# A change to a kernel

A Trainium2 kernel in Tile. Each change is traced through the code before it is run; then its result is given, and at the end why.

## The inputs

From the reference program:

~~~python
D_MODEL = 1024
BATCH = 1
SEQ = 512
DEPTH = 2
ATT_HEADS = 8
ATT_HEAD_DIM = 64
ATT_WIDTH = ATT_HEADS * ATT_HEAD_DIM
DILATED_PATTERNS = ((128, 1), (512, 4), (2048, 16))
ATT_BLOCK = 128
ROPE_THETA = 500000.0
ROPE_DIM = ATT_HEAD_DIM // 4
MLSTM_HEADS = 4
MLSTM_HEAD_DIM = 128
MLSTM_WIDTH = MLSTM_HEADS * MLSTM_HEAD_DIM
MLSTM_CHUNK = 64
CONV_WIDTH = 4
FORGET_BIAS = 3.0
D_FF = 4 * D_MODEL
NORM_EPS = 1e-6
COL_AQ = 0
COL_AK = COL_AQ + ATT_WIDTH
COL_AV = COL_AK + ATT_WIDTH
COL_MQ = COL_AV + ATT_WIDTH
COL_MK = COL_MQ + MLSTM_WIDTH
COL_MV = COL_MK + MLSTM_WIDTH
COL_MO = COL_MV + MLSTM_WIDTH
COL_MI = COL_MO + MLSTM_WIDTH
COL_MF = COL_MI + MLSTM_HEADS
COL_GA = COL_MF + MLSTM_HEADS
COL_GB = COL_GA + D_MODEL
D_IN = COL_GB + D_MODEL
GRID_W = 64
CTX_LEN = 256
N_MIXERS = 4
Q_BLOCK = 128
ROPE_BASE = 10000.0
EPS = 1e-6
F32 = jnp.float32
MLA_HEADS = 16
MLA_Q_RANK = 384
MLA_KV_RANK = 256
MLA_NOPE = 64
MLA_ROPE = 32
MLA_V = 64
MLA_WIDTH = MLA_HEADS * MLA_V
def setup_inputs(seed=0):
    out = dict(first_inputs(seed))
    for name, value in second_inputs(seed + 1).items():
        if name != "x":
            out[name + "_2"] = value
    return out
def setup_inputs(seed=0):
    import zlib
    import numpy as np
    out = dict(_drawn_inputs(seed))
    spreads = {}
    factors = {'conv_b': 5.617,
     'mlstm_norm_w': 2.667,
     'ada_b_2': 2.739,
     'mla_q_norm_2': 8.0,
     'mla_w_uq_2': 3.212,
     'mla_kv_norm_2': 8.0,
     'gla_b_gf_2': 6.236,
     'gla_b_gb_2': 7.545,
     'gla_o_norm_2': 5.84}
    for name, (base, spread) in spreads.items():
        noise = np.random.default_rng([zlib.crc32(name.encode()), seed]).standard_normal(out[name].shape)
        drawn = base * np.exp(spread * noise) if base else spread * noise
        out[name] = __import__('jax').numpy.asarray(drawn.astype(out[name].dtype))
    for name, factor in factors.items():
        out[name] = (out[name] * factor).astype(out[name].dtype)
    return out
~~~

## The kernel

This version passes the check below. Parts that the changes do not touch are left out, as marked.

~~~python
import itertools
import math
from contextlib import ExitStack
import numpy as np
import concourse.bass as bass
import concourse.tile as tile
from concourse import mybir
F32 = mybir.dt.float32
F32R = mybir.dt.float32r
I32 = mybir.dt.int32
U32 = mybir.dt.uint32
AF = mybir.ActivationFunctionType
OP = mybir.AluOpType
AX = mybir.AxisListType
PSUM = bass.MemoryType.PSUM
D = 1024
S = 512
EPS = 1e-6
NEG = -1.0e30
C_AQ, C_AK, C_AV, C_MQ, C_MK, C_MV, C_MO = (512 * i for i in range(7))
C_MI = 3584
C_GA, C_GB = 3592, 4616
def _tall(w, c0, n=128):
    k = w.shape[0] // 128
    return w[:, c0:c0 + n].reshape(k, 128, n).transpose(1, 0, 2).reshape(128, k * n)
def _wide(w, k0, c0, n=512):
    return w[k0 * 128:(k0 + 2) * 128, c0:c0 + n].reshape(2, 128, n).transpose(1, 0, 2).reshape(128, 2 * n)
def _cols(v):
    return v.reshape(-1, 128).T
# ... lines 30 to 49 left out
def pack_cols(a, l):
    b = a["b_in"][l]
    cw = a["conv_w"][l].reshape(4, 8, 128).transpose(2, 0, 1).reshape(128, 32)
    return np.ascontiguousarray(np.concatenate([
        _cols(b[C_MQ:C_MV]), cw, _cols(a["conv_b"][l]), _cols(b[C_MO:C_MI]),
        _cols(b[C_GA:C_GB]), _cols(b[C_GB:]), _cols(a["mlstm_norm_w"][l]),
        np.pad(b[C_MI:C_GA], (0, 120))[:, None]], axis=1))
# ... lines 57 to 73 left out
def pack_gla(a):
    w, wo = a["gla_w_in_2"][0], a["gla_w_out_2"][0]
    k, q = ([_tall(w, c + 128 * h) for h in range(4)] for c in (512, 0))
    v, gate, o = ([[_wide(m, 2 * i, c + 512 * b) for i in range(4)] for b in range(2)]
                  for m, c in ((w, 1024), (w, 2048), (wo, 0)))
    u = [_tall(np.tile(w[:, 3072:3104], (1, 4)), 0)] + k + q + v[0] + v[1]
    return _units(u + gate[0] + gate[1] + o[0] + o[1])
def _units(u):
    m = np.zeros((len(u), 128, 1024), np.float32)
    for i, x in enumerate(u):
        m[i, :, :x.shape[1]] = x
    return m
def pack_gates(a):
    g = np.zeros((32, 2, 512), np.float32)
    g[16:32, 0] = a["gla_w_gb_2"][0]
    g[0:16, 1] = a["gla_w_gf_2"][0]
    return np.tile(g.reshape(32, 1024), (4, 1))
def constants():
# ... lines 92 to 115 left out
    c["inv"] = np.tile(inv.astype(np.float32), (128, 1))
# ... lines 117 to 141 left out
def f32(ap):
    return ap.bitcast(F32)
class Prog:
    def __init__(self, tc, A, ctx):
        self.tc, self.nc, self.A, self.ctx = tc, tc.nc, A, ctx
        self.const = self.pool("const", 1)
        self.res = self.pool("res", 1)
        self.raw = self.pool("raw", 2)
        self.spl = self.pool("spl", 4)
        self.sm = self.pool("sm", 4)
        self.mhalf = self.const.tile([128, 4], F32, name="mhalf")
        self.nc.gpsimd.memset(self.mhalf, -0.5)
        self.zero = self.const.tile([128, 1], F32, name="zero")
        self.nc.gpsimd.memset(self.zero, 0.0)
        self.ident = self.load(self.const, "k_ident", [128, 128], "ident")
    def pool(self, name, bufs, stack=None, **kw):
        return (stack or self.ctx).enter_context(self.tc.tile_pool(name=name, bufs=bufs, reuse_waits="tile", **kw))
    def load(self, pool, key, shape, name, dtype=F32, ap=None, **kw):
        t = pool.tile(shape, dtype, name=name, **kw)
        self.nc.sync.dma_start(t, self.A[key] if ap is None else ap)
        return t
    def rows(self, pool, ap, n, name, **kw):
        t = pool.tile([128, n], F32, name=name, **kw)
        self.nc.sync.dma_start(t, bass.AP(tensor=ap.tensor, offset=ap.offset, ap=[[0, 128], [1, n]]))
        return t
    def psum(self, st, **banks):
        self.ps = {k: (self.pool("ps" + k, n, st, space=PSUM), 512 * b) for k, (n, b) in banks.items()}
    def bank(self, k):
        pool, n = self.ps[k]
        return pool.tile([128, n], F32, name=k)
    def bankA(self):
        return self.bank("A")
    def bankS(self):
        return self.bank("S")
    def bankT(self):
        return self.bank("T")
    def bankO(self):
        return self.bank("O")
    def bankB(self):
        return self.bank("B")
    def split(self, hi, lo, src, scale=None):
        nc = self.nc
        if scale is None:
            nc.scalar.activation(hi, src, AF.Copy)
            nc.vector.tensor_tensor(lo, src, f32(hi), op=OP.subtract)
        else:
            nc.scalar.activation(hi, src, AF.Copy, scale=scale)
            nc.vector.scalar_tensor_tensor(lo, src, scale, f32(hi), op0=OP.mult, op1=OP.subtract)
    def stream(self, key):
        units = self.A[key]
        state = {"i": 0}
        def nxt(n=1024):
            i = state["i"]
            state["i"] += 1
            raw = self.raw.tile([128, 1024], F32, name="raw")
            self.nc.sync.dma_start(raw[:, 0:n], units[i][:, 0:n])
            w = self.spl.tile([128, 2, 1024], F32R, name="spl")
            self.split(w[:, 0, 0:n], w[:, 1, 0:n], raw[:, 0:n])
            return w
        nxt.state = state
        return nxt
    def mm3(self, ps, lh, ll, rh, rl, start, stop):
        mm = self.nc.tensor.matmul
        mm(ps, lh, rh, start=start, stop=False)
        mm(ps, lh, rl, start=False, stop=False)
        mm(ps, ll, rh, start=False, stop=stop)
    def rstd(self, ssq, n, name="rstd"):
        nc = self.nc
        w = ssq.shape[1]
        ms = self.sm.tile([128, w], F32, name="ms")
        nc.vector.tensor_scalar(ms, ssq, 1.0 / n, EPS, op0=OP.mult, op1=OP.add)
        r = self.sm.tile([128, w], F32, name=name)
        nc.gpsimd.tensor_tensor(r, ms, self.mhalf[:, 0:w], op=OP.pow)
        return r
    def norm_T(self, xs, wbc, pool, tag, dst, t):
        nc = self.nc
        xn = pool.tile([128, 1024], F32, name="xn", tag=tag)
        ssq = self.sm.tile([128, 1], F32, name="ssq")
# ... lines 220 to 228 left out
def rms(P, dst, x, row, junk):
    ssq = P.sm.tile([128, 1], F32, name="ssq")
    P.nc.scalar.activation(junk, x, AF.Square, accum_out=ssq)
    r = P.rstd(ssq, D)
    P.nc.vector.scalar_tensor_tensor(dst, x, r, row, op0=OP.mult, op1=OP.mult)
def act_of(tiles):
    return lambda k: (tiles[k // 4][:, 0, k % 4], tiles[k // 4][:, 1, k % 4])
def trig_tables(P, ck):
# ... lines 237 to 239 left out
    posf = ck.tile([128, 4], F32, name="posf")
    nc.vector.tensor_copy(posf, pos)
    ang = ck.tile([128, 2, 4, 8], F32, name="ang")
# ... lines 243 to 247 left out
    rn = ck.tile([128, 2, 4, 8], F32, name="rn")
# ... lines 249 to 257 left out
    trig = ck.tile([128, 2, 4, 8], F32, name="trig")
    nc.scalar.activation(trig, ang, AF.Sin)
    return tuple(trig[:, i][:, :, None, :].to_broadcast([128, 4, 8, 8]) for i in range(2))
def first_block(P, xs, mod, pool):
# ... lines 262 to 265 left out
    def big(i, dtype=F32R):
        return (pool if i < 3 else rest).tile([128, 2, 4, 512], dtype, name="big", tag=f"big{i}")
# ... lines 268 to 274 left out
    for l in range(2):
        W = P.stream(f"wl{l}")
# ... lines 277 to 283 left out
        hb = tmp.tile([128, 24], F32, name="hb")
        nc.vector.tensor_scalar(hb, cl[:, 48:72], 0.5, None, op0=OP.mult)
        hb_mo, hb_ga, hb_gb, h_nw = hb[:, 0:4], hb[:, 4:12], hb[:, 12:20], hb[:, 20:24]
        def wide_z(c, evac):
            b = P.rows(one, A["b_in"][l][c:c + 512], 512, "bias")
            us = [W() for _ in range(4)]
            for t in range(4):
                ps = P.bankA()
                wide_acc(P, ps, us, act, t, 8)
                evac(t, ps, b)
        def tall(ps, w, a, ks, n0=0, n1=512, off=0):
            u = w.rearrange("p s (k n) -> p s k n", n=128)
            for i, k in enumerate(ks):
                hi, lo = a(k)
                P.mm3(ps[:, n0:n1], u[:, 0, off + i], u[:, 1, off + i], hi[:, n0:n1], lo[:, n0:n1],
                      i == 0, i == len(ks) - 1)
        qk = big(2, F32)
        av = vp.tile([128, 4, 512], F32, name="av", tag="av")
        for i, (c, dst) in enumerate(((C_AQ, qk[:, 0]), (C_AK, qk[:, 1]), (C_AV, av))):
# ... lines 303 to 305 left out
            if i < 2:
                z = dst.rearrange("p t (h d) -> p t h d", d=64)
                t1, t2 = z[:, :, :, 0:8], z[:, :, :, 8:16]
                ro = one.tile([128, 4, 4, 8, 8], F32, name="ro", tag="q4")
# ... lines 310 to 315 left out
        graw = one.tile([128, 64], F32, name="graw")
        nc.sync.dma_start(graw, A[f"wg{l}"])
        gw = one.tile([128, 2, 8, 8], F32R, name="gw")
# ... lines 319 to 324 left out
        gz = one.tile([8, 512], F32, name="gz", tag="Mr")
# ... lines 326 to 329 left out
        sp = one.tile([128, 512], F32, name="sp", tag="Mb")
# ... lines 331 to 334 left out
        ar = one.tile([128, 2, 512], F32, name="ar", tag="q4")
# ... lines 336 to 338 left out
        Mr = one.tile([128, 512], F32, name="Mr", tag="Mr")
# ... lines 340 to 346 left out
        aT = one.tile([128, 4, 4], F32, name="aT")
        nc.vector.tensor_copy(aT, pcv[0][:, :, :, 0])
        eT = one.tile([128, 4, 4], F32, name="eT")
        nc.scalar.activation(eT, pcv[1][:, :, :, 0], AF.Exp)
        mv = vp.tile([128, 4, 4, 129], F32, name="mv", tag="mv")
        nc.gpsimd.memset(mv[:, :, :, 128], 1.0)
        def put_mv(t, ps, b):
            nc.vector.tensor_tensor(mv[:, t, :, 0:128], ps.rearrange("p (h n) -> p h n", h=4),
                                    b.rearrange("p (h n) -> p h n", h=4), op=OP.add)
# ... lines 356 to 358 left out
        def softmax(hp, t, qT, kT):
            n, w = (t + 1) * 128, max(256, (t + 1) * 128)
            ps = []
            for hh in range(2):
# ... lines 363 to 366 left out
                p = pp.tile([128, 512], F32, name="p")
                mx = P.sm.tile([128, 1], F32, name="mx")
                nc.vector.tensor_tensor_reduce(p[:, 0:n], pss[:, 0:n], dil[:, 512 - n:512], 1.0, NEG, OP.add, OP.max, mx)
                nc.vector.tensor_scalar(mx, mx, -1.0, None, op0=OP.mult)
                sl = P.sm.tile([128, 1], F32, name="sl")
# ... lines 372 to 376 left out
        def weigh(hp, t, ps):
# ... lines 378 to 381 left out
            for p in ps:
# ... lines 383 to 385 left out
                pts.append(tmp.tile([128, 512], F32, name="pt"))
# ... lines 387 to 394 left out
        def attention():
            before = None
            for hp in range(4):
                parts = []
                for i, (name, tag, scale) in enumerate((("qT", "q4", 0.125), ("kT", "k4", None))):
# ... lines 400 to 402 left out
                    parts.append(one.tile([128, 2, 512], F32R, name=name, tag=tag))
# ... lines 404 to 412 left out
        def mlstm():
            for h in range(4):
                mqk = tmp.tile([128, 2, 512], F32, name="mqk", tag="qm")
                for i in range(2):
# ... lines 417 to 419 left out
                    u = tmp.tile([128, 515], F32, name="u", tag="u")
# ... lines 421 to 433 left out
                som = one.tile([128, 512], F32, name="som")
# ... lines 435 to 439 left out
                Mb = one.tile([128, 512], F32, name="Mb", tag="Mb")
                nc.scalar.activation(Mb, psM, AF.Copy)
                Md = tmp.tile([128, 4, 128], F32, name="Md", tag="yf")
                nc.vector.tensor_tensor(Md, psM.rearrange("p (t n) -> p t n", t=4),
                                        anti[:, None, :].to_broadcast([128, 4, 128]), op=OP.add)
                hn = tmp.tile([128, 4, 128], F32, name="hn", tag="yf")
                psn = {}
                def scores(t):
                    pss = P.bankS()
                    dt = tmp.tile([128, 4, 128], F32, name="dt")
                    for s in range(t + 1):
                        nc.tensor.matmul(pss[:, s * 128:(s + 1) * 128], mk[:, s * 128:(s + 1) * 128],
                                         mq[:, t * 128:(t + 1) * 128], start=True, stop=True)
                        nc.scalar.activation(dt[:, s], Md[:, t] if s == t else Mb[:, t * 128:(t + 1) * 128], AF.Exp,
                                             scale=-1.0, bias=aT[:, s, h:h + 1])
                    nc.vector.scalar_tensor_tensor(dt[:, 0:t + 1],
                                                   pss[:, 0:(t + 1) * 128].rearrange("p (s n) -> p s n", n=128),
                                                   qk_scale, dt[:, 0:t + 1], op0=OP.mult, op1=OP.mult)
                    return dt
                def values(t, dt):
# ... lines 460 to 466 left out
                    rd = P.sm.tile([128, 2], F32, name="rd")
# ... lines 468 to 470 left out
                    ssq = P.sm.tile([128, 2], F32, name="ssq4")
# ... lines 472 to 479 left out
                for t in range(4):
                    nxt = scores(t + 1) if t < 3 else None
                    values(t, dt)
                    dt = nxt
# ... lines 484 to 487 left out
                y = tmp.tile([128, 512], F32, name="yf", tag="yf")
# ... lines 489 to 492 left out
        for kh in range(2):
            mx_T = big(2)
            for j in range(4 * kh, 4 * kh + 4):
                tg = []
                for b in (hb_ga, hb_gb):
                    ps = P.bankA()
                    tall(ps, W(), act, range(8))
                    g = (tmp if j % 2 else pp).tile([128, 512], F32, name="tg", tag="pt" if j % 2 else "p")
# ... lines 501 to 510 left out
            if kh:
                norm = Norm(P, xs, A["norm_mlp_w"][l], one, tmp, big)
            add_wide(P, W, act_of([mx_T]), xs, 0.5, norm if kh else None)
        act2 = act_of(norm.dst)
        for g in range(2):
            mod.fetch(l, g, vp)
        fs = {}
        for b in range(9):
            if b < 8:
                fs[b] = big((3, 4, 2)[b % 3])
                ws = [W() for _ in range(4)] if b == 0 else None
                for n0, n1 in ((0, 256), (256, 512)) if b == 0 else ((0, 512),):
                    for j in range(4):
                        ps = P.bankA()
                        tall(ps, ws[j] if ws else W(), act2, range(8), n0, n1)
                        r = tmp.tile([128, 512], F32, name="r", tag="yf")[:, n0:n1]
                        nc.scalar.activation(r, ps[:, n0:n1], AF.Relu)
# ... lines 528 to 534 left out
            if b == 7 and l == 1:
                H = Tokens(*(big(i) for i in (2, 0, 1)))
# ... lines 537 to 541 left out
            if b == 8:
                if l == 0:
                    norm = done = Norm(P, xs, A["norm_mix_w"][1], one, tmp, big)
                else:
                    enter.scale(0)
                    enter.before = P.rows(one, A["final_norm_w"][0], 1024, "frow", tag="k4")
                    def done(t):
                        enter(t, xs[t])
# ... lines 550 to 555 left out
    def __init__(self, P, xs, w, one, tmp, big):
        self.wbc = P.rows(one, w, 1024, "wbc", tag="k4")
        self.dst = [big(i) for i in range(2)]
        self.P, self.xs, self.tmp = P, xs, tmp
    def __call__(self, t):
        self.P.norm_T(self.xs, self.wbc, self.tmp, "qm", self.dst, t)
def add_wide(P, W, a, xs, scale, done=None):
    us = {}
    order = [(ch, t) for ch in range(2) for t in range(4)]
    for ch, t in sorted(order, key=lambda p: p[::-1]) if done else order:
        if ch not in us:
            us[ch] = [W() for _ in range(2)]
        ps = P.bankA()
        wide_acc(P, ps, us[ch], a, t, 4)
        xv = xs[t][:, ch * 512:(ch + 1) * 512]
        P.nc.vector.scalar_tensor_tensor(xv, ps, scale, xv, op0=OP.mult, op1=OP.add)
        if done and ch:
            done(t)
def alternate(*parts):
    parts = list(parts)
    while parts:
        parts = [p for p in parts if next(p, parts) is not parts]
def both(*parts):
    parts = list(parts)
    while parts:
        for p in list(parts):
            if next(p, parts) is parts:
                parts.remove(p)
            else:
                yield
def wide_acc(P, ps, us, a, t, nk):
    for k in range(nk):
        hi, lo = a(k)
        u = us[k // 2].rearrange("p s (k n) -> p s k n", k=2)
        P.mm3(ps, hi[:, t * 128:(t + 1) * 128], lo[:, t * 128:(t + 1) * 128],
              u[:, 0, k % 2], u[:, 1, k % 2], k == 0, k == nk - 1)
class Modulation:
    def __init__(self, P):
# ... lines 594 to 597 left out
        self.cond = sb.tile([128, 8, 32], F32, name="cond")
        nc.gpsimd.memset(self.cond, 0.0)
        th = sb.tile([128, 8, 2], F32, name="cth")
# ... lines 601 to 606 left out
        self.m = [sb.tile([128, 24, 2], F32, name=f"mod{i}") for i in range(2)]
    def fetch(self, i, g, pool):
        w = pool.tile([128, 4, 512], F32, name="ada", tag=("mv", "av")[g % 2])
        self.P.nc.scalar.dma_start(w.rearrange("p k n -> p (k n)"), self.P.A[f"ada{i}"][g])
        self.w[g % 2] = w
    def use(self, i, g, pool, tag):
# ... lines 613 to 622 left out
        m = pool.tile([128, 512], F32, name="mrow", tag=tag)
# ... lines 624 to 629 left out
def spread(P, dst, cols):
    nc = P.nc
    for g in range(2):
        ps = P.bankT()
        for k in range(4):
            nc.tensor.transpose(ps[:, k * 128:(k + 1) * 128], cols[:, 4 * g + k:4 * g + k + 1].to_broadcast([128, 128]), P.ident)
        nc.scalar.activation(dst[:, g * 512:(g + 1) * 512], ps, AF.Copy)
class Tokens:
    def __init__(self, c, x0, x1):
        self.c, self.x = c.rearrange("p a b n -> p (a b n)").rearrange("p (a b n) -> p a b n", a=2, b=8), (x0, x1)
    def put(self, P, xn, t, shift):
        nc = P.nc
        o = slice(t % 4 * 128, (t % 4 + 1) * 128)
        for g in range(2):
            ps = P.bankT()
            for k in range(4):
                nc.tensor.transpose(ps[:, k * 128:(k + 1) * 128], xn[:, (4 * g + k) * 128:(4 * g + k + 1) * 128], P.ident)
            for k in range(4 * g, 4 * g + 4):
                hi, lo = (v[:, o] for v in self.all(k, t > 3))
                v, b = ps[:, k % 4 * 128:(k % 4 + 1) * 128], shift[:, k:k + 1]
                nc.scalar.activation(hi, v, AF.Identity, bias=b)
                nc.vector.scalar_tensor_tensor(lo, v, b, f32(hi), op0=OP.add, op1=OP.subtract)
    def all(self, k, ctx):
        v = self.c[:, :, k] if ctx else self.x[k // 4][:, :, k % 4]
        return v[:, 0], v[:, 1]
    def still(self, t, k):
        return tuple(v[:, t % 4 * 128:(t % 4 + 1) * 128] for v in self.all(k, t > 3))
# ... lines 657 to 669 left out
class Entry:
    def __init__(self, P, H, mod, norm_g, pool, tag, work, work_tag):
        self.P, self.H, self.mod = P, H, mod
        self.gcol = P.load(pool, None, [128, 8], "gcol", ap=norm_g)
        self.pool, self.tag, self.work, self.work_tag = pool, tag, work, work_tag
        self.row, self.before = {}, None
    def scale(self, c):
        row = self.row[c] = self.pool.tile([128, 1024], F32, name="row", tag=self.tag)
        col = self.P.sm.tile([128, 8], F32, name="acol")
        self.P.nc.vector.scalar_tensor_tensor(col, self.mod[:, 8:16, c], 1.0, self.gcol, op0=OP.add, op1=OP.mult)
        spread(self.P, row, col)
    def __call__(self, t, x):
        P, c = self.P, int(t > 3)
        xn = self.work.tile([128, 1024], F32, name="xn", tag=self.work_tag)
        if self.before is not None:
            rms(P, x, x, self.before, xn)
        rms(P, xn, x, self.row[c], xn)
        self.H.put(P, xn, t, self.mod[:, 0:8, c])
def gate_row(P, g, mod, c):
    col = P.sm.tile([128, 8], F32, name="acol")
    P.nc.vector.tensor_scalar(col, mod[:, 16:24, c], 0.5, None, op0=OP.mult)
    spread(P, g, col)
def rotate(P, pool, v, tab):
    nc = P.nc
    z = v.rearrange("p (a b c) -> p a b c", a=2, b=2)
    x1, x2 = z[:, :, 0], z[:, :, 1]
    ro = pool.tile([128, 4, 2, 8], F32, name="ro")
    for i, (x, f) in enumerate(((x1, 0), (x2, 1), (x2, 0), (x1, 1))):
        nc.vector.tensor_tensor(ro[:, i], x, tab[:, f], op=OP.mult)
    nc.vector.tensor_tensor(x1, ro[:, 0], ro[:, 1], op=OP.subtract)
    nc.vector.tensor_tensor(x2, ro[:, 2], ro[:, 3], op=OP.add)
TILES = (4, 5, 0, 1, 2, 3)
PARTS = ((1, 512, 256), (0, 0, 512))
def mla(P, xs, mod, H, before, keep):
    nc, A = P.nc, P.A
    right = P.pool("mr", 1, keep, side="right")
    cqT = right.tile([128, 2, 3, 768], F32R, name="cqT", tag="cq")
    ckT = right.tile([128, 2, 2, 768], F32R, name="ckT", tag="ck")
    sgp = P.pool("ms", 8, keep, side="right")
    sg = [sgp.tile([128, 768], F32, name="sg") for _ in range(8)]
    W = P.stream("mla")
# ... lines 711 to 713 left out
    kr = ck.tile([128, 256], F32, name="kr")
    nc.gpsimd.memset(kr[:, 0:64], 0.0)
    rope = P.load(ck, "k_grid", [128, 4, 2, 2, 8], "grid")
    with ExitStack() as s1:
# ... lines 718 to 721 left out
        def low_rank(n, row, dst):
            def evac(t, ps):
                z = tmp.tile([128, 384], F32, name="lr")
                ssq = P.sm.tile([128, 1], F32, name="ssq")
# ... lines 726 to 733 left out
                def later():
                    pt = P.bankT()
                    for k in range(n // 128):
                        nc.tensor.transpose(pt[:, k * 128:(k + 1) * 128], z[:, k * 128:(k + 1) * 128], P.ident)
                    o = slice(t * 128, (t + 1) * 128)
                    P.split(dst[:, 0, :, o], dst[:, 1, :, o], pt[:, 0:n].rearrange("p (k n) -> p k n", n=128))
# ... lines 740 to 755 left out
    with st as s2:
        P.psum(s2, S=(2, 2), T=(3, 1), O=(1, 1))
        kp, pp, one, qp = (P.pool(*x, s2) for x in (("m2k", 3), ("m2p", 3), ("m2o", 1), ("m2q", 4)))
        kTs = [one.tile([96, 2, 768], F32R, name=f"kT{i}") for i in (2, 3, 0, 1)]
        kTs = kTs[2:] + kTs[:2]
        tab = one.tile([128, 512], F32, name="tab")
        nc.sync.dma_start(tab[64:128], A["k_gridT"])
        V = [vp.tile([128, 1024], F32, name="V") for _ in range(6)]
        banks = itertools.cycle((P.bankS, P.bankT, P.bankS))
        def bank():
            return next(banks)()
# ... lines 767 to 773 left out
        def prepare(hp, bank=P.bankT):
# ... lines 775 to 777 left out
            qTs[hp] = [qp.tile([96, 2, 768], F32R, name="qT") for _ in range(2)]
# ... lines 779 to 804 left out
            def put_v(t, ps):
                nc.vector.tensor_copy(V[t][:, b * 512:(b + 1) * 512], ps)
            wide(P, us, lambda t, k: tuple(ckT[:, i, k, t * 128:(t + 1) * 128] for i in range(2)), 2, 512, TILES,
                 put_v, bank)
        def softmax(hp, c, t0):
            two, m, c0 = (2, 256, 512) if c else (1, 768, 0)
            ps = []
            for i in range(2):
                qT, kT = qTs[hp][i], kTs[(2 * hp + i) % 4]
                pss = P.bankS()
                for t in range(two):
                    q = slice(c0 + (t0 + t) * 128, c0 + (t0 + t + 1) * 128)
                    for o, w in ((512, 256),) if c else ((0, 512), (512, 256)):
                        d = pss[:, t * m + o - c0:t * m + o - c0 + w]
                        P.mm3(d, qT[:, 0, q], qT[:, 1, q], kT[:, 0, o:o + w], kT[:, 1, o:o + w], True, True)
                mx = P.sm.tile([128, 2], F32, name="mx")
                nc.vector.tensor_reduce(mx[:, 0:two], pss[:, 0:two * m].rearrange("p (t n) -> p t n", t=two),
                                        AX.X, OP.max, negate=True)
                p = pp.tile([128, 768], F32, name="p")
                sl = P.sm.tile([128, 2], F32, name="sl")
# ... lines 825 to 833 left out
        def weigh(hp, c, t0, ps):
            two, m, c0 = (2, 256, 512) if c else (1, 768, 0)
            if t0 == 0:
                weigh.o = P.bankO()
            pts = []
            for p in ps:
                pt = kp.tile([128, 768], F32, name="pt")
# ... lines 841 to 847 left out
            for t in range(two):
                for k in range(m // 128):
                    for i in range(2):
                        h = 2 * hp + i
                        nc.tensor.matmul(weigh.o[64 * i:64 * i + 64, (t0 + t) * 128:(t0 + t + 1) * 128],
                                         V[4 * c + k][:, h * 64:(h + 1) * 64],
                                         pts[i][:, t * m + k * 128:t * m + (k + 1) * 128],
                                         start=(k == 0), stop=(k == m // 128 - 1))
            n = 256 if c else 512
            if (t0 + two) * 128 == n:
                v = sg[hp][:, c0:c0 + n]
                nc.vector.tensor_tensor(v, v, weigh.o[:, 0:n], op=OP.mult)
        steps = [(hp, c, t) for hp in range(8) for c, t in ((1, 0), (0, 0), (0, 1), (0, 2), (0, 3))]
        before = None
        for hp, c, t in steps:
            if c:
                ready = prepare(hp + 1) if hp < 7 else iter(())
            now = (hp, c, t, softmax(hp, c, t))
            next(ready, None)
# ... lines 867 to 871 left out
    hi = right.tile([128, 6, 768], F32R, name="hi", tag="cq")
    hi = [hi[:, j] for j in range(6)] + [vp.tile([128, 768], F32R, name="hi", tag="V") for _ in range(2)]
    lo = [(sgp if hp else vp).tile([128, 768], F32R, name="lo", tag="sg" if hp else "V") for hp in range(8)]
    cs = right.tile([128, 2, 1024], F32, name="cs", tag="ck")
    def finish(done):
# ... lines 877 to 879 left out
        G = {}
        for c in (1, 0):
            G[c] = vp.tile([128, 1024], F32, name="G", tag="V")
            gate_row(P, G[c], mod, c)
        for kh in range(2):
            us = {}
            order = [(ch, t) for ch in range(2) for t in TILES]
            for ch, t in [(ch, t) for t in TILES for ch in range(2)] if kh else order:
                if ch not in us:
                    us[ch] = [W() for _ in range(2)]
                c = slice(ch * 512, (ch + 1) * 512)
                dst = xs[t] if t < 4 else cs[:, t - 4]
                def evac(t, ps):
                    y = vp.tile([128, 512], F32, name="y", tag="V")
                    nc.vector.tensor_tensor(y, ps, G[int(t > 3)][:, c], op=OP.mult)
                    nc.vector.tensor_tensor(dst[:, c], dst[:, c], y, op=OP.add)
# ... lines 896 to 900 left out
def view(ap, offset, *dims):
    return bass.AP(tensor=ap.tensor, offset=ap.offset + offset, ap=[list(ap.ap[0])] + [list(d) for d in dims])
def gla(P, xs, finish, keep, mod, out):
# ... lines 904 to 907 left out
    def bank():
        return P.bank(next(banks))
    left = P.pool("gl", 1, st)
    H = Tokens(*(left.tile([128, 2, 4, 512], F32R, name=n, tag=n) for n in ("sg", "hx0", "hx1")))
# ... lines 912 to 918 left out
    W = P.stream("gla")
    bg = P.load(left, "gla_b", [128, 8], "bg")
    mask_f = P.load(P.raw, "k_levels", [128, 7, 128], "levels", tag="raw")
    mask = left.tile([128, 7, 128], mybir.dt.uint8, name="mask")
    nc.vector.tensor_copy(mask, mask_f)
    on_row = P.rows(left, A["gla_o_norm"][0], 256, "on_row")
    right = P.pool("gr", 1, st, side="right")
    kbp, accp, kap = (P.pool(n, 2, st, side="right") for n in ("gkb", "gacc", "gka"))
    gw_raw = P.load(P.raw, "gla_g", [128, 1024], "gw_raw", tag="raw")
    gwr = right.tile([128, 1792], F32R, name="gwr", tag="s0")
    gw, rT = gwr[:, 0:1024], gwr[:, 1024:1792]
    nc.scalar.activation(gw, gw_raw, AF.Copy)
    for p in (32, 96):
        nc.vector.tensor_tensor(gw[p:p + 32], gw_raw[p:p + 32], f32(gw[p:p + 32]), op=OP.subtract)
    qk = [right.tile([128, 3, 512], F32, name=f"qk{h}") for h in range(4)]
    kc = [accp.tile([128, 2, 256], F32, name="kc", tag="acc") for _ in range(2)]
    def tall(w, c, n):
        u = w.rearrange("p s (k n) -> p s k n", k=8)
        ps = P.bankA()[:, 0:n]
        for k in range(8):
            P.mm3(ps, u[:, 0, k], u[:, 1, k], *H.all(k, c), k == 0, k == 7)
        return ps
    def put_r(w, c, o, n):
        ps = tall(w, c, n)
        nc.scalar.activation(rT[:, o:o + n], ps, AF.Copy)
        nc.vector.tensor_tensor(rT[64:128, o:o + n], ps[64:128], f32(rT[64:128, o:o + n]), op=OP.subtract)
    def put_k(h, w, c, o, n):
        ps = tall(w, c, n)
        nc.scalar.activation(kc[h // 2][:, h % 2] if c else qk[h][:, 2], ps, AF.Copy)
    def put_q(h):
        nc.scalar.activation(qk[h][:, 1], tall(W(), 0, 512), AF.Copy, scale=128 ** -0.5)
    ws = [W() for _ in range(4)]
    for c, o, n in PARTS:
        put_r(ws[0], c, o, n)
        for h in range(3):
            put_k(h, ws[h + 1], c, o, n)
    w = W()
    for c, o, n in PARTS:
        put_k(3, w, c, o, n)
    eg = [right.tile([128, 2, 512], F32, name=f"eg{h}") for h in range(4)]
    ex = right.tile([128, 8, 512], F32, name="ex", tag="vx")
    gc = right.tile([128, 8, 256], F32, name="gc", tag="kd")
    ec = right.tile([128, 8, 256], F32, name="ec", tag="vc")
    for i in range(8):
        for c, o, n in PARTS:
            g, e = (gc[:, i], ec[:, i]) if c else (eg[i % 4][:, i // 4], ex[:, i])
            ps = bank()[:, 0:n]
            nc.tensor.matmul(ps, gw[:, i * 128:(i + 1) * 128], rT[:, o:o + n], start=True, stop=True)
            nc.vector.tensor_scalar(g, ps, bg[:, i:i + 1], 0.0, op0=OP.add, op1=OP.min)
            nc.scalar.activation(e, ps, AF.Abs, bias=bg[:, i:i + 1])
            nc.scalar.activation(e, e, AF.Exp, scale=-1.0)
    for e in (ex, ec):
        nc.scalar.activation(e, e, AF.Ln, bias=1.0)
    e4 = ex.rearrange("p (d h) n -> p d h n", d=2)
    for h in range(4):
        nc.vector.tensor_tensor(eg[h], eg[h], e4[:, :, h], op=OP.subtract)
        nc.scalar.activation(eg[h], eg[h], AF.Exp, scale=1.0 / 16)
    for h in range(4):
        put_q(h)
    vx = right.tile([128, 4, 1024], F32, name="vx")
    gate, S0s = {}, []
    def of_ctx():
        nc.vector.tensor_tensor(gc, gc, ec, op=OP.subtract)
        pc = right.tile([128, 8, 256], F32, name="pc", tag="vc")
        zb = P.zero.to_broadcast([128, 256])
        for i in range(8):
            nc.vector.tensor_tensor_scan(pc[:, i], gc[:, i], zb, 0.0, op0=OP.add, op1=OP.add)
        last = left.tile([128, 4], F32, name="last")
        nc.vector.tensor_scalar(last, pc[:, 4:8, 255], 1.0 / 16, None, op0=OP.mult)
        kd = right.tile([128, 2, 4, 256], F32, name="kdec", tag="s0")
        nc.gpsimd.memset(kd[:, 0, :, 0:1], 1.0)
        nc.scalar.activation(kd[:, 0, :, 1:256], pc[:, 0:4, 0:255], AF.Exp, scale=1.0 / 16)
        for h in range(4):
            nc.scalar.activation(kd[:, 1, h], pc[:, 4 + h], AF.Exp, scale=-1.0 / 16, bias=last[:, h:h + 1])
        kdT = right.tile([128, 2, 4, 2, 128], F32, name="kdT", tag="kd")
        for d in range(2):
            for i in range(2):
                v = kd[:, d, 2 * i:2 * i + 2]
                nc.vector.tensor_tensor(v, v, kc[i], op=OP.mult)
                pt = P.bankT()
                for j in range(4):
                    nc.tensor.transpose(pt[:, j * 128:(j + 1) * 128], v[:, j // 2, j % 2 * 128:(j % 2 + 1) * 128], P.ident)
                nc.scalar.activation(kdT[:, d, 2 * i:2 * i + 2], pt.rearrange("p (h t n) -> p h t n", h=2, t=2), AF.Copy)
        return kdT
    def dense():
        for b in range(2):
            us = [W() for _ in range(4)]
            for t in TILES[2:] + TILES[:2]:
                if b == 0 and t == 4:
                    kdT = of_ctx()
                    vc = right.tile([128, 2, 1024], F32, name="vc")
                    S0 = right.tile([128, 2, 4, 256], F32, name="S0", tag="s0")
                    S0s.append(S0)
                d = (vx[:, t] if t < 4 else vc[:, t - 4])[:, b * 512:(b + 1) * 512]
                wide(P, us, H.still, 8, 512, (t,), lambda t, ps: nc.scalar.activation(d, ps, AF.Copy) and None)
                yield
            for h in (2 * b, 2 * b + 1):
                for d in range(2):
                    ps = bank()[:, 0:256]
                    for t in range(2):
                        nc.tensor.matmul(ps, kdT[:, d, h, t], vc[:, t, h * 256:(h + 1) * 256], start=(t == 0), stop=(t == 1))
                    nc.vector.tensor_copy(S0[:, d, h], ps)
            yield
        sg = gate[0] = left.tile([128, 4, 1024], F32, name="sg")
        for b in range(2):
            us = [W() for _ in range(4)]
            for t in range(4):
                v = sg[:, t, b * 512:(b + 1) * 512]
                def put(t, ps):
                    nc.scalar.activation(v, ps, AF.Tanh, scale=0.5)
                    nc.vector.scalar_tensor_tensor(v, v, 1.0, ps, op0=OP.add, op1=OP.mult)
                wide(P, us, H.still, 8, 512, (t,), put)
                yield
    held = {}
    def levels(h):
        q, k = qk[h][:, 1], qk[h][:, 2]
        acc = accp.tile([128, 4, 128], F32, name="acc")
        kb = kbp.tile([128, 512], F32, name="kb")
        T = kap.tile([128, 512], F32, name="T")
        Te = eg[h].rearrange("p d n -> p (d n)")
        ps = bank().rearrange("p (t n) -> p t n", t=4)
        for t in range(4):
            o = slice(t * 128, (t + 1) * 128)
            nc.tensor.matmul(ps[:, t], k[:, o], q[:, o], start=True, stop=True)
        nc.vector.scalar_tensor_tensor(acc, ps, 2.0, P.ident[:, None].to_broadcast([128, 4, 128]), op0=OP.mult, op1=OP.mult)
        nc.scalar.activation(kb, k, AF.Copy)
        nc.vector.tensor_tensor(qk[h][:, 0], q, eg[h][:, 0], op=OP.mult)
        nc.vector.tensor_tensor(q, q, eg[h][:, 1], op=OP.mult)
        yield
        tot = eg[h]
        for lv in range(7):
            m = 1 << lv
            n = 512 // m
            if lv:
                ka = kap.tile([128, 512], F32, name="ka")
                for o, x in ((0, k), (m, kb)):
                    nc.scalar.activation(view(ka, o, (2 * m, n // 2), (1, m)), view(x, o, (2 * m, n // 2), (1, m)), AF.Copy)
            else:
                ka = k
            ps = bank().rearrange("p (t n) -> p t n", t=4)
            for t in range(4):
                nc.tensor.matmul(ps[:, t], ka[:, t * 128:(t + 1) * 128],
                                 view(qk[h], t * 128, (2 * m, 64 // m), (512 + m, 2), (1, m)), start=True, stop=True)
            nc.vector.copy_predicated(acc, mask[:, lv, None].to_broadcast([128, 4, 128]), ps)
            z = view(qk[h], 0, (512 + m, 2), (2 * m, n // 2), (1, m))
            nc.vector.tensor_tensor(z, z, view(tot, 1, (n - 1, 2), (2, n // 2), (0, m)), op=OP.mult)
            for o, x, p in ((0, k, n + 1), (m, kb, 0)):
                z = view(x, o, (2 * m, n // 2), (1, m))
                nc.vector.tensor_tensor(z, z, view(tot, p, (2, n // 2), (0, m)), op=OP.mult)
            if lv < 6:
                nxt = Te[:, n:2 * n] if lv else T
                nxt = nxt.rearrange("p (d n) -> p d n", d=2)
            else:
                nxt = P.sm.tile([128, 2, 4], F32, name="tot")
            tv = tot.rearrange("p d (n s) -> p d n s", s=2)
            nc.vector.tensor_tensor(nxt, tv[:, :, :, 0], tv[:, :, :, 1], op=OP.mult)
            tot = nxt
            yield
        held[h] = acc, kb, tot
    def tail(h):
        acc, kb, tot = held[h]
        kt = right.tile([128, 2, 3, 128], F32, name="kt", tag="kd")
        S = right.tile([128, 2, 3, 256], F32, name="S", tag="vc")
        at = [{3: S0s[0][:, 0, h]}, {0: S0s[0][:, 1, h]}]
        for d, x in ((0, kb), (1, qk[h][:, 2])):
            pt = P.bankT()
            for j in range(3):
                o = (j + 1 - d) * 128
                nc.tensor.transpose(pt[:, j * 128:(j + 1) * 128], x[:, o:o + 128], P.ident)
            nc.scalar.activation(kt[:, d], pt[:, 0:384].rearrange("p (j n) -> p j n", j=3), AF.Copy)
        yield
        for i in range(3):
            for d in range(2):
                t = i if d else 3 - i
                ps = P.bankT()[:, 0:256]
                nc.tensor.matmul(ps, kt[:, d, t - 1 + d], vx[:, t, h * 256:(h + 1) * 256], start=True, stop=True)
                nc.vector.scalar_tensor_tensor(S[:, d, i], at[d][t], tot[:, d, t:t + 1], ps, op0=OP.mult, op1=OP.add)
                at[d][t + 2 * d - 1] = S[:, d, i]
        yield
        po = P.bank("O").rearrange("p (t n) -> p t n", t=4)
        for t in range(4):
            o = slice(t * 128, (t + 1) * 128)
            nc.tensor.matmul(po[:, t], acc[:, t], vx[:, t, h * 256:(h + 1) * 256], start=True, stop=False)
            for d in range(2):
                nc.tensor.matmul(po[:, t], qk[h][:, d, o], at[d][t], start=False, stop=(d == 1))
        yield
        on = right.tile([128, 4, 256], F32, name="on", tag=f"eg{h}")
        ssq = P.sm.tile([128, 4], F32, name="ssq4")
        for t in range(4):
            nc.scalar.activation(on[:, t], po[:, t], AF.Square, accum_out=ssq[:, t:t + 1])
        r = P.rstd(ssq, 256, "rstd4")
        for t in range(4):
            nc.vector.scalar_tensor_tensor(on[:, t], po[:, t], r[:, t:t + 1], on_row, op0=OP.mult, op1=OP.mult)
        held[h] = on
        yield
    two = itertools.chain
    core = two(both(levels(0), levels(1)), tail(0), both(levels(2), two(tail(1), levels(3))), tail(2), tail(3))
    next_fill = [0]
    fill = dense()
    for i, _ in enumerate(core):
        while next_fill[0] < 8+i*0.45:
            next_fill[0] += 1
            next(fill, None)
    for _ in fill:
        pass
    sg = gate[0]
    G = right.tile([128, 1024], F32, name="G", tag="qk0")
    gate_row(P, G, mod, 0)
    row = P.rows(right, A["final_g"][0], 1024, "frow", tag="qk1")
    oT = [left.tile([128, 2, 4, 512], F32R, name="oT", tag=f"hx{g}") for g in range(2)]
    for g in range(2):
        for h in (2 * g, 2 * g + 1):
            v = sg[:, :, h * 256:(h + 1) * 256]
            nc.vector.tensor_tensor(v, v, held[h], op=OP.mult)
        for t in range(4):
            ps = P.bankT()
            for k in range(4):
                nc.tensor.transpose(ps[:, k * 128:(k + 1) * 128], sg[:, t, (4 * g + k) * 128:(4 * g + k + 1) * 128], P.ident)
            d = oT[g][:, :, :, t * 128:(t + 1) * 128]
            P.split(d[:, 0], d[:, 1], ps.rearrange("p (k n) -> p k n", k=4))
    for b in range(2):
        us = [W() for _ in range(4)]
        def evac(t, ps):
            c = slice(b * 512, (b + 1) * 512)
            y = accp.tile([128, 512], F32, name="y", tag="acc")
            nc.vector.tensor_tensor(y, ps, G[:, c], op=OP.mult)
            nc.vector.tensor_tensor(xs[t][:, c], xs[t][:, c], y, op=OP.add)
            if b:
                rms(P, xs[t], xs[t], row, right.tile([128, 1024], F32, name="sq", tag=f"qk{2 + t % 2}"))
                nc.sync.dma_start(out[t * 128:(t + 1) * 128], xs[t])
        wide(P, us, lambda t, k: tuple(oT[k // 4][:, s, k % 4, t * 128:(t + 1) * 128] for s in range(2)), 8, 512, range(4), evac)
    st.close()
def program(tc, A, out):
    with ExitStack() as ctx:
        P = Prog(tc, A, ctx)
        xs = [P.load(P.res, None, [128, 1024], f"x{t}", ap=A["x"][t * 128:(t + 1) * 128]) for t in range(4)]
        mod = Modulation(P)
        before, keep = ExitStack(), ExitStack()
        H = first_block(P, xs, mod, P.pool("hx", 1, before))
        finish = mla(P, xs, mod.m[0], H, before, keep)
        gla(P, xs, finish, keep, mod.m[1], out)
_OUT = (1, 512, 1024)
def kernel(**inputs):
    import concourse.bacc as bacc
    from concourse.bass_utils import run_bass_kernel_spmd
    arrays = layout({k: np.asarray(v) for k, v in inputs.items()})
    nc = bacc.Bacc("TRN2", target_bir_lowering=False, num_devices=1)
    A = {k: nc.dram_tensor(f"in_{k}", v.shape, mybir.dt.from_np(v.dtype), kind="ExternalInput").ap()
         for k, v in arrays.items()}
    out = nc.dram_tensor("out_0", _OUT, F32, kind="ExternalOutput").ap()
    with tile.TileContext(nc) as tc:
        program(tc, A, out.rearrange("b s d -> (b s) d"))
    r = run_bass_kernel_spmd(nc, [{f"in_{k}": v for k, v in arrays.items()}], core_ids=[0])
    return r.results[0]["out_0"]
~~~

## The check

Each version is built for the chip and then run in the instruction-level simulator with its race detector on. The run must end, and the outputs must be finite and agree with the reference within bounds. A version can fail by a data race, a semaphore race, a deadlock, NaN or inf, wrong values, a read of memory that it has not written, or a refusal by the build. The simulator fills memory that was never written with NaN and refuses most reads of bytes that still belong to an earlier tile. Tile gives a tile its slot at its first write; tiles of one tag take their slots in the order in which the code first writes them, while other ready work may be reordered; a deadlock over slots is found when the kernel is built. The race detector takes semaphore waits and drains, with what follows from them, as order. Queue order serves between TensorE's matmuls and transposes, except in the row-tile case below; on another engine it does not order a compute instruction's write after an earlier compute instruction's read, whatever the distance. It also counts as data races, when nothing orders them, two engines on one PSUM bank and 32-partition quadrant, reads included; two matmuls from different row tiles of one tiling mode into one bank and quadrant; and two Pool instructions in which different Q7 cores both read or both write the same 16 partitions, the cores being counted from each operand's start partition. A wait on an engine's compute instruction covers its earlier compute instructions. Most reads of SBUF or PSUM bytes last written under another tensor's name are refused, padding included.

## Change 1, to the kernel above

~~~diff
--- before.py
+++ after.py
@@ -1116,7 +1116,7 @@
     next_fill = [0]
     fill = dense()
     for i, _ in enumerate(core):
-        while next_fill[0] < 8+i*0.45:
+        while next_fill[0] < (7+i*0.44 if i<16 else 14+(i-15)*.25):
             next_fill[0] += 1
             next(fill, None)
     for _ in fill:
~~~

### Trace

1. The diff has one hunk. It replaces the fill threshold `8+i*0.45` by `(7+i*0.44 if i<16 else 14+(i-15)*.25)`. It moves the points at which `dense()` advances between steps of `core`. No tile, tag, shape or instruction is altered. The places affected are the code order of `dense` against `levels` and `tail`: tags "kd", "vc", "s0", "acc", "sg", the PSUM cycle `bank()`, and the `W()` stream.

2. Yields of `dense`. Each `b` of the first loop yields for six tiles (0,1,2,3,4,5) and once after the S0 matmuls, so 7, and 14 for both. The gate loop yields 2 × 4 = 8. The total is 22, and a 23rd call ends it. `of_ctx()` runs in call 5. The last reads of `kdT` and `vc` fall in call 14. `sg` is first written in call 15.

3. Yields of `core`. `levels` yields 1 + 7 = 8, so `both(levels(0), levels(1))` gives i = 0..15. `tail` yields 4 times, so `tail(0)` is i = 16..19. The second `both` gives 8 + 4 + 8 = 20, i = 20..39. `tail(2)` is 40..43 and `tail(3)` 44..47.

4. New counts. i=0: 7 gives 7 calls. i=1: 7.44 gives 8. i=8: 10.52 gives 11. i=13: 12.72 gives 13. i=14: 13.16 gives 14. i=15: 13.6, still 14. i=16: 14.25 gives 15. i=20: 15.25 gives 16. i=40: 20.25 gives 21. i=44: 21.25 gives 22. i=47: exactly 22, no more. `for _ in fill` then ends the generator. The old threshold gave 15 at i=15 and reached 22 at about i=31.

5. Does `tail(0)` now come before work it depends on? Its first step, before i=16 is delivered, writes `kt` with tag "kd", the slot of `kdT`; its second writes `S` with tag "vc", the slot of `vc`. Both pools hold one buffer. By step 4, call 14 is finished after i=14, and call 14 holds `nc.tensor.matmul(ps, kdT[:, d, h, t], vc[:, t, ...` for h = 2, 3 and the copies to `S0`. All readers of the old tiles are therefore coded before `kt` and `S`. The margin is one core step.

6. Are the values read by the tails coded earlier? `S0s[0]` is appended in call 5 and filled for h = 0, 1 in call 7 and h = 2, 3 in call 14. `vx[:, t, h*256:...]` for h = 0, 1 comes from calls 1 to 4, and for h = 2, 3 from calls 8 to 11. `tail(0)` starts after call 14, so every read follows its write, under the same name.

7. Tag "acc". `levels(0)` codes its `acc` before the first fill, while `kc[0]` still has a reader in `of_ctx`. Does the change delay that reader? At i=0 seven calls run at once, which includes call 5, and `levels(1)` is coded after that. The relative order of `of_ctx` and both `acc` tiles stays exactly what it was; its vector multiplies need transposed nothing from `levels`.

8. Tag "sg" in `left`. The earlier tile is `H.c`, read through `H.still` for t = 4, 5, last in call 13. `sg` starts in call 15. The order inside one generator cannot change.

9. Weight stream. Only `dense` calls `W()` between `put_q` and the output loop; the final drain precedes the output loop. The unit index therefore keeps its order, and the four "spl" buffers serve one group of four at a time.

10. PSUM. `levels` consumes each `bank()` tile in the step that makes it. Only `po` in bank "O" crosses a yield, from the third to the fourth step of `tail`. For `tail(0)`, i=18 gives 14.75, so no call falls between. For `tail(1)`, i=25 and 26 give 16.5 and 16.75 against 17, again none. For `tail(2)`, i=42 gives 20.75 against 21, none; `tail(3)`, i=46 gives 21.75 against 22, none. The bank names in the cycle and the body of `wide` are left out. In `gla` Tile orders the accesses to each bank.

11. End state. `gate[0]` is set in call 15, and `sg` is fully written by call 22, before `sg = gate[0]` and the multiply with `held[h]`. The tags "eg{h}", "kb" and "tot" are touched only by `core`, whose order is unchanged.

12. Weighing. The riskiest access is the first write of `kt` and `S` over `kdT` and `vc`. It is closed by 7+14*0.44 = 13.16, which forces call 14 before `tail(0)`. The rest only spreads the gate work later. The forecast is a pass, with small doubt over the unseen `wide`.

Verdict before the run: it passes the check (chance of passing: 94 in 100).

### Result

The version passed the check.

## Why change 1 passed

A near version deadlocked:

~~~text
DeadlockException: Deadlock detected!
Tile frow_18975 (needed by I-18976, InstDMACopy from kernel.py::165) is waiting for a slot of tag 'qk1' of pool 'gr' (bufs=1); all of that tag's slots are held by qk1_17123.
Tile kt_18205 (needed by I-18211, InstActivation from kernel.py::1088) is waiting for a slot of tag 'kd' of pool 'gr' (bufs=1); all of that tag's slots are held by kdT_17792.
Tile kb_18449 (needed by I-18457, InstActivation from kernel.py::1044) is waiting for a slot of tag 'kb' (without tag= or offset=, a tile's tag is its name) of pool 'gkb' (bufs=2); all of that tag's slots are held by kb_17892, kb_18289.
[cut]
~~~

From that version to this one:

~~~diff
--- before.py
+++ after.py
@@ -1117,5 +1117,5 @@
     fill = dense()
     for i, _ in enumerate(core):
-        while next_fill[0] < 7+i*0.25:
+        while next_fill[0] < (7+i*0.44 if i<16 else 14+(i-15)*.25):
             next_fill[0] += 1
             next(fill, None)
~~~

The change holds because all of `kdT`'s readers are coded before `kt` takes its slot. Pool "gr" gives tag "kd" one buffer, shared by `gc`, `kdT` and `kt`, and tiles of one tag are first written in code order. The last readers, `nc.tensor.matmul(ps, kdT[:, d, h, t], ...` for h = 2, 3, lie in call 14 of `dense()`. `core` spends i = 0..15 on `levels(0)` and `levels(1)`, so `tail(0)` writes `kt` just after the fill at i = 15. The new threshold at i = 14 is 7+14*0.44 = 13.16, which forces call 14.

The near version's `7+i*0.25` reaches only 10.75 at i = 15, so 11 calls. Call 14 would come after i = 25 (13.25), behind `tail(0)`. Its message names this pair: kt_18205 waits for tag 'kd', held by kdT_17792. The waits for 'kb' and 'qk1' are likely downstream. The message, cut, does not print what kept call 14's matmuls from running; a PSUM bank or engine queue held behind `kt` is likely, and gla's bank counts are left out. The rule rests on the code, on slot order and on the message.

On a chip. No chip run of this version is shown, and a pass in the simulator leaves that open.

The trace in hindsight. The forecast was right. Step 5, on the counts of steps 2 to 4, decided it, with its margin of one core step.

Step 4: "reached 22 at about i=31" is false; 8+29*0.45 = 21.05, so call 22 came at i = 29. Step 5: "Both pools hold one buffer" is false; "kd" and "vc" are two tags of the one pool "gr". Step 11: "touched only by `core`" is false for "eg{h}"; the `eg` tiles are allocated and written before `core` starts.

Step 10 rested partly on left-out bank names and the body of `wide`; the pass settles that doubt for the simulator.

To carry over. When a change retimes one generator against another, count the calls made before the second takes a one-buffer tag, and check that every reader of the tag's earlier tile is already coded by then, or else depends on nothing held behind the new tile's write, since other ready work may be reordered.
